# A change to a kernel

A Trainium2 kernel in Tile. Each change is traced through the code before it is run; then its result is given, and at the end why.

## The inputs

From the reference program:

~~~python
D_MODEL = 1024
BATCH = 1
SEQ = 256
DEPTH = 4
N_MIXERS = 4
N_S5_LAYERS = (DEPTH + 3) // 4
N_MLSTM_LAYERS = (DEPTH + 2) // 4
N_FOX_LAYERS = (DEPTH + 1) // 4
N_RWKV_LAYERS = DEPTH // 4
NORM_EPS = 1e-6
D_FF = 4 * D_MODEL
S5_GROUP_CH = 16
S5_GROUPS = D_MODEL // S5_GROUP_CH
S5_STATE = 64
S5_DT_MIN = 1e-3
S5_DT_MAX = 1e-1
M_HEADS = 8
M_V_DIM = D_MODEL // M_HEADS
M_QK_DIM = M_V_DIM // 2
M_CONV = 4
M_CHUNK = 64
M_NORM_EPS = 1e-6
ML_IN = 2 * M_HEADS * M_QK_DIM + 2 * M_HEADS * M_V_DIM + 2 * M_HEADS
F_HEAD_DIM = 64
F_HEADS = D_MODEL // F_HEAD_DIM
F_QBLOCK = 128
F_IN = 4 * F_HEADS * F_HEAD_DIM + F_HEADS
R_HEAD_DIM = 64
R_HEADS = D_MODEL // R_HEAD_DIM
R_DECAY_LORA = int(max(32, round(1.8 * D_MODEL ** 0.5 / 32) * 32))
R_AAA_LORA = int(max(32, round(1.8 * D_MODEL ** 0.5 / 32) * 32))
R_GATE_LORA = int(max(32, round(0.6 * D_MODEL ** 0.8 / 32) * 32))
R_LN_EPS = 64e-5
R_IN = 3 * D_MODEL + R_DECAY_LORA + R_AAA_LORA + R_GATE_LORA
~~~

The reference program's inputs, by name, type and shape:

~~~text
x: float32 [1, 256, 1024]
mlp_norm_g: float32 [4, 1024]
mlp_w_up: float32 [4, 1024, 4096]
mlp_w_down: float32 [4, 4096, 1024]
final_norm_g: float32 [1024]
s5_norm_g: float32 [1, 1024]
s5_a_re: float32 [1, 64, 64]
s5_a_im: float32 [1, 64, 64]
s5_log_dt: float32 [1, 64]
s5_b_re: float32 [1, 64, 64, 16]
s5_b_im: float32 [1, 64, 64, 16]
s5_c_re: float32 [1, 64, 16, 64]
s5_c_im: float32 [1, 64, 16, 64]
s5_d: float32 [1, 1024]
s5_w_glu: float32 [1, 1024, 2048]
s5_b_glu: float32 [1, 2048]
ml_norm_g: float32 [1, 1024]
ml_w_in: float32 [1, 1024, 3088]
ml_conv_w: float32 [1, 4, 1024]
ml_conv_b: float32 [1, 1024]
ml_b_i: float32 [1, 8]
ml_b_f: float32 [1, 8]
ml_head_g: float32 [1, 1024]
ml_w_out: float32 [1, 1024, 1024]
fox_norm_g: float32 [1, 1024]
fox_w_in: float32 [1, 1024, 4112]
fox_b_f: float32 [1, 16]
fox_w_out: float32 [1, 1024, 1024]
rw_norm_g: float32 [1, 1024]
rw_mu: float32 [1, 6, 1024]
rw_w_in: float32 [1, 1024, 3360]
rw_w0: float32 [1, 1024]
rw_w_up: float32 [1, 64, 1024]
rw_a0: float32 [1, 1024]
rw_a_up: float32 [1, 64, 1024]
rw_g_up: float32 [1, 160, 1024]
rw_k_k: float32 [1, 1024]
rw_k_a: float32 [1, 1024]
rw_r_k: float32 [1, 16, 64]
rw_ln_g: float32 [1, 1024]
rw_ln_b: float32 [1, 1024]
rw_w_out: float32 [1, 1024, 1024]
~~~

## The kernel

This version passes the check below. Parts that the changes do not touch are left out, as marked.

~~~python
from contextlib import ExitStack
import numpy as np
import concourse.bass as bass
import concourse.tile as tile
from concourse import mybir
F32 = mybir.dt.float32
F32R = mybir.dt.float32r
U8 = mybir.dt.uint8
AF = mybir.ActivationFunctionType
ALU = mybir.AluOpType
AX = mybir.AxisListType
PSUM = bass.MemoryType.PSUM
D = 1024
T = 256
KT = 8
NEG = -1.0e30
NRAW, NHL = 3, 3
class Event:
    def __init__(self):
        self.at = None
class Clock:
# ... lines 22 to 39 left out
        off, ps = a.bass_ap.offset, ap[0][0]
# ... lines 41 to 44 left out
    def see(self, i):
# ... lines 46 to 103 left out
        elif e == "DVE":
            srcs = [x for x in ins if x.ap and len(list(x.ap)) > 1 and max(m for _, m in list(x.ap)[1:]) > 1]
            two = len(srcs) > 1 or any(bass.MemoryType.PSUM in str(x.bass_ap.space) for x in ins + outs) or op in ("TensorReduce", "BNStats")
# ... lines 107 to 124 left out
class Order:
    def __init__(self, K, stage):
        self.seq, self.tasks = [], {}
        for part in SEQ.get(stage, "").split():
            name, _, n = part.partition("*")
            self.seq += [name] * int(n or 1)
        self.clock = K.clock
    def spawn(self, name, gen, prio=0):
        ev = Event()
        assert name not in self.tasks
        self.tasks[name] = [gen, None, ev, prio, len(self.tasks), self.clock.mark]
        return ev
    def fire(self, ev):
        ev.at = max(self.clock.mark, self.cur)
    def run(self):
        c = self.clock
        free = lambda t: t[1] is None or t[1].at is not None
        while self.tasks:
# ... lines 143 to 148 left out
            else:
                names = [n for n, t in self.tasks.items() if free(t)]
                assert names, "tasks wait for each other"
                ready = [n for n in names if self.tasks[n][5] <= c.now + 0.2]
# ... lines 153 to 166 left out
            elif r is WAIT:
                t[5] = c.mark
SEQ = {
    "s5": (
        "i0*2 t0 w i0*2 t3 t0 v0 t0 u i1*2 i0*2 i1 s0 i0 s0 i0 v1 s0 i1 t2*2 t1*3 b y3 i1 y2 y0 y1 i1 t2 s1 w i2 "
        "v2 i3 y0 i1 i2*3 v3 i3 i2*2 s2 s1*2 i2 t3*2 y0*2 i1 s2 i3 i2 i3*2 s2 y1 b u t3 y1 i3 y1 u y2 y1 w u i3 "
        "y2*3 s3 v3 i3*2 u*2 s3 u s3 y3*2 u*2 w*2 y3 u w u y3 w u*3 w u*3 w*5 u w*3 "),
    "mlstm": (
        "h3 m h1 h0 h2 h4 h5 h6 h7 o0 o1 m*2 g o3 m h3 m h0 g h1 h2 m g h0 h1 h3 h2 o2 m*16 h3 h0 h1 m h0 m h1 m*2 "
        "o0 h2 m h3 h2 m h4 o0 o1 m h7 m h4 h5 h4 m h6 o1 h5*2 h7 o2*2 m h6 o3 m h6 m o3 h7 o0*5 o1*4 o2 o1*2 o2*6 "
        "o3*2 h0 h1 h2 h3 "),
    "fox": (
# ... lines 179 to 190 stand in the diff
    f()
    yield
class Trunk:
    def __init__(self, ctx, tc, i, o):
        self.tc, self.nc, self.i, self.o = tc, tc.nc, i, o
        self.nps, self.tags = 0, ("ps", "pa")
        self.ahead, self.x, self.sq, self.nxt = {}, None, None, None
# ... lines 198 to 204 left out
        self.wraw = P(name="wraw", bufs=NRAW)
        self.whl = P(name="whl", bufs=NHL)
        self.ev = P(name="ev", bufs=2)
        self.sm = P(name="sm", bufs=2)
        self.pacc = P(name="pacc", bufs=1, space=PSUM)
        self.pp = P(name="pp", bufs=2, space=PSUM)
# ... lines 211 to 218 left out
        self.ident = self.const.tile([128, 128], F32, name="ident")
        nc.sync.dma_start(out=self.ident, in_=i["ident"])
        for tt in range(2):
# ... lines 222 to 225 left out
    def ps(self, name="ps", tag=None):
        self.nps += 1
        return self.pp.tile([128, 512], F32, name=name, tag=tag or self.tags[self.nps % len(self.tags)])
    def weights(self, src, pool=None):
# ... lines 230 to 235 left out
        hi = (pool or self.whl).tile([128, D], F32R, name="wh", tag="wh")
        lo = (pool or self.whl).tile([128, D], F32R, name="wl", tag="wl")
# ... lines 238 to 240 left out
        for src in srcs:
            w = self.weights(src)
            self.ahead[(src.tensor.name, src.offset)] = w
    def split(self, hi, lo, src):
        self.nc.scalar.activation(out=hi, in_=src, func=AF.Copy)
        self.nc.vector.tensor_tensor(out=lo, in0=src, in1=hi.bitcast(F32), op=ALU.subtract)
    def turn(self, out, in_, rows):
        ident = self.ident[rows, rows]
# ... lines 249 to 252 left out
    def square(self, tt, n):
        if self.sq is None:
            self.sq = self.sm.tile([128, 2, 2], F32, name="sq", tag="sq")
# ... lines 256 to 258 left out
    def meansq(self):
# ... lines 260 to 264 left out
        sq, self.sq = self.sq, None
        ss = self.sm.tile([128, 2], F32, name="ss", tag="ss")
        nc.vector.tensor_tensor(out=ss, in0=sq[:, 0], in1=sq[:, 1], op=ALU.add)
        ms = self.sm.tile([128, 2], F32, name="ms", tag="ms")
        nc.vector.tensor_scalar(out=ms, in0=ss, scalar1=1.0 / D, scalar2=1e-6, op0=ALU.mult, op1=ALU.add)
        return ms
    def rsqrt(self, out, in_):
        n = in_.shape[-1]
        self.nc.gpsimd.tensor_tensor(out=out, in0=in_, in1=self.mhalf[:, :n], op=ALU.pow)
    def rstd(self):
        ms = self.meansq()
        r = self.sm.tile([128, 2], F32, name="rstd", tag="rstd")
        self.rsqrt(r, ms)
        return r
    def turned(self, n, accs=False):
        ps = []
        for kp in (2 * n, 2 * n + 1):
            p = self.pacc.tile([128, 512], F32, name="xt", tag=f"acc{kp}") if accs else self.ps("xt")
            for j in range(2):
                k = 2 * kp + j
                for tt in range(2):
                    self.nc.tensor.transpose(p[:, j * T + tt * 128:j * T + tt * 128 + 128],
                                             self.h[tt][:, k * 128:(k + 1) * 128], self.ident)
            ps.append(p)
        return ps
# ... lines 290 to 294 left out
        for kp, p in zip((2 * n, 2 * n + 1), self.turned(n, accs)):
# ... lines 296 to 309 left out
    def rstd_row(self, r):
        nc = self.nc
        p = self.ps("rb")
        for tt in range(2):
            d = self.ev.tile([128, 128], F32, name="diag", tag="diag", bufs=2)
            nc.vector.tensor_scalar(out=d, in0=self.ident, scalar1=r[:, tt:tt + 1], scalar2=None, op0=ALU.mult)
            nc.tensor.matmul(p[:, tt * 128:tt * 128 + 128], self.ones[:, :128], d, start=True, stop=True)
        rb = self.xtp.tile([128, T], F32, name="rbc", tag="rbc")
        nc.scalar.copy(out=rb, in_=p[:, :T])
        return rb
    def mmA(self, out, src, xhl):
        nc = self.nc
        wh, wl = self.weights(src)
# ... lines 323 to 328 left out
        p = out[0] if f0 else self.ps("pa")
        for f, src in enumerate(srcs, f0):
# ... lines 331 to 336 left out
        ps = [self.ps("pa") for _ in groups]
# ... lines 338 to 350 left out
    def projN(self, srcs, x, out):
        nc = self.nc
        p = self.pp.tile([128, 512], F32, name="pa", tag="pa", bufs=2)
        for f, src in enumerate(srcs):
            w = self.wraw.tile([128, D], F32, name="w", tag="w")
            nc.sync.dma_start(out=w, in_=src)
            for k in range(KT):
                nc.tensor.matmul(p[:, f * T:(f + 1) * T], w[:, k * 128:(k + 1) * 128], x[:, k],
                                 start=(k == 0), stop=(k == KT - 1))
                if k % 2 and k < KT - 1:
                    yield GO
            if f == len(srcs) - 1:
                out.append(p)
            yield GO
# ... lines 365 to 368 left out
        wh, wl = self.weights(src)
        for tt in range(2):
# ... lines 371 to 379 left out
    def resid(self, acc, tt, n, scale=None):
        nc = self.nc
        hs = self.h[tt][:, n * 512:(n + 1) * 512]
# ... lines 383 to 387 left out
    def tail(self, acc, last, scale=None, pool=None):
        nc = self.nc
        srcs, hi, lo = last
        ws = [self.weights(src, pool) for src in srcs]
        gcol, first, sq = self.nxt
# ... lines 393 to 403 left out
        for tt in range(2):
# ... lines 405 to 417 left out
        od = Order(self, f"mlp{l}")
# ... lines 419 to 428 left out
                hi = self.ev.tile([128, 512], F32R, name="hi", tag="hi")
                lo = self.ev.tile([128, 512], F32R, name="lo", tag="lo")
# ... lines 431 to 458 left out
        for tt in range(2):
# ... lines 460 to 466 left out
        for tt in range(2):
# ... lines 468 to 470 left out
    od = Order(K, "s5")
    R = (slice(0, 64), slice(64, 128))
    with ExitStack() as st:
        P = lambda **k: st.enter_context(K.tc.tile_pool(**k))
        one = P(name="s51", bufs=1)
        dbl = P(name="s52", bufs=2)
# ... lines 477 to 501 left out
        ar, ai = par[:, 0], par[:, 1]
# ... lines 503 to 520 left out
        tmp = one.tile([128, 2, 32, 2], F32, name="tmp")
# ... lines 522 to 556 left out
        rb = K.rstd_row(K.rstd())
        rm = K.ev.tile([128, 64, 4], F32, name="rm", tag="hi")
        rs = one.tile([128, 64], F32, name="rs")
# ... lines 560 to 568 left out
        s4 = [128, 2, 8, 4, 16]
        ang, hi, lo = new("ang"), new("hi"), new("lo")
        bk = 1.5 * 2.0 ** 9
# ... lines 572 to 583 left out
        b3 = lambda a: a.unsqueeze(3).broadcast_to(s4)
        evs = lambda: [Event() for _ in range(4)]
        kt_ev, in_ev, turn_ev, out_ev, scan_ev, y_ev, g_ev = [evs() for _ in range(7)]
# ... lines 587 to 743 left out
            z = K.ev.tile([128, 512], F32, name="z2", tag="s")
# ... lines 745 to 769 left out
            acc1.extend([K.pp.tile([128, 512], F32, name=f"g{n}", tag=("ps", "pa")[n % 2]) for n in range(4)])
# ... lines 771 to 792 left out
        gcol, first, _ = K.nxt
        K.fetch(first[:1])
        for tt in range(2):
# ... lines 796 to 818 left out
def two(a, b):
    return [a[2 * b], a[2 * b + 1]]
def fox(K):
    nc, i = K.nc, K.i
    od = Order(K, "fox")
    with ExitStack() as st:
        P = lambda **k: st.enter_context(K.tc.tile_pool(**k))
        one = P(name="fx1", bufs=1)
        dbl = P(name="fx2", bufs=2)
        xhl = K.xT(VEC["fox_norm_g"])
        r = K.rstd()
        rb = K.rstd_row(r)
        rb2 = rb.unsqueeze(1).broadcast_to([128, 2, T])
        rh = one.tile([128, 2], F32, name="rh")
        nc.vector.tensor_scalar(out=rh, in0=r, scalar1=0.5, scalar2=None, op0=ALU.mult)
        bias = [one.tile([128, 16, 128], F32, name="bias0"), one.tile([128, 16, T], F32, name="bias1")]
# ... lines 835 to 837 left out
        bias_ev, v_ev = Event(), Event()
        pair_ev = [Event() for _ in range(8)]
        gate_ev = [Event() for _ in range(4)]
# ... lines 841 to 855 left out
            pc = K.ps("pc")
# ... lines 857 to 880 left out
                s = K.ps("sc")
# ... lines 882 to 890 left out
                rs = dbl.tile([128, 2], F32, name="rs", tag="rs", bufs=4)
# ... lines 892 to 937 left out
            hi = K.ev.tile([128, 512], F32R, name="hi", tag="hi")
            lo = K.ev.tile([128, 512], F32R, name="lo", tag="lo")
# ... lines 940 to 981 left out
        K.tail(acc, last, pool=P(name="fx3", bufs=2))
def mlstm(K):
    nc, i = K.nc, K.i
    od = Order(K, "mlstm")
    V = VEC
    with ExitStack() as st:
        P = lambda **k: st.enter_context(K.tc.tile_pool(**k))
        one = P(name="ml1", bufs=1)
        dbl = P(name="ml2", bufs=2)
        xhl = K.xT(V["ml_norm_g"])
        r = K.rstd()
        rb = K.rstd_row(r)
# ... lines 994 to 1005 left out
        gate_ev, v_ev = Event(), Event()
# ... lines 1007 to 1089 left out
        def outp(b):
            yield head_ev[2 * b]
            yield head_ev[2 * b + 1]
            mv = dbl.tile([128, 2, 2, 2], F32, name="mv", tag="mv")
            c = dbl.tile([128, 2, 2], F32, name="c", tag="c")
            c2 = dbl.tile([128, 2, 2], F32, name="c2", tag="c2")
            yn = dbl.tile([128, 2, 2, 128], F32, name="yn", tag="yn")
            for j in range(2):
                for tt in range(2):
                    bs = dbl.tile([128, 6], F32, name="bs", tag="bs", bufs=4)
# ... lines 1100 to 1118 left out
            py = K.ps("py")
# ... lines 1120 to 1125 left out
            hi = K.ev.tile([128, 512], F32R, name="hi", tag="hi")
            lo = K.ev.tile([128, 512], F32R, name="lo", tag="lo")
# ... lines 1128 to 1170 left out
        K.tail(acc, last, pool=P(name="ml3", bufs=2))
def rwkv(K):
    nc, i = K.nc, K.i
    od = Order(K, "rwkv")
    V = VEC
    SHAPE4 = [128, 4, 4, 64]
    R = (slice(0, 64), slice(64, 128))
    with ExitStack() as st:
        P = lambda **k: st.enter_context(K.tc.tile_pool(**k))
        one = P(name="rw1", bufs=1)
        dbl = P(name="rw2", bufs=2)
        col = lambda n, c: K.vecs[:, V[n] + c:V[n] + c + 1]
        cst = one.tile([128, 324], F32, name="cst")
        nc.scalar.dma_start(out=cst, in_=i["rw_cst"])
        mask, mask_a, bones, mask_d = cst[:, :128], cst[:, 128:192], cst[:, 192:320], cst[:, 320:324]
# ... lines 1186 to 1188 left out
        up = K.whl.tile([128, D], F32, name="up", tag="wl")
        nc.scalar.dma_start(out=up, in_=i["rw_up"])
        der = one.tile([128, 32], F32, name="der")
        vs = lambda n, w: K.vecs[:, V[n]:V[n] + w]
        nc.vector.tensor_scalar(out=der[:, :24], in0=vs("rw_w0", 24), scalar1=0.5, scalar2=None, op0=ALU.mult)
        nc.vector.tensor_scalar(out=der[:, 24:32], in0=vs("rw_k_a", 8), scalar1=-0.5, scalar2=1.0, op0=ALU.mult, op1=ALU.add)
# ... lines 1195 to 1218 stand in the diff
        X = [one.tile([128, 2, 4, 4, 128], F32, name=f"X{hf}") for hf in range(2)]
        bk, bkT = [None] * 4, [None] * 4
        prod, bv = [None] * 4, [None] * 4
# ... lines 1222 to 1239 stand in the diff
            flat = lambda t: t.rearrange("p a c t -> p (a c t)")
            pw, pq = K.ps("pw", "ps"), K.ps("pq", "ps")
            for j in range(2):
                fs = slice((2 * b + j) * 128, (2 * b + j + 1) * 128)
                nc.tensor.matmul(pw[:, j * T:(j + 1) * T], up[R[0], fs], tw[R[0]], start=True, stop=True)
                nc.tensor.matmul(pq[:, j * T:(j + 1) * T], up[R[1], fs], tw[R[1]], start=True, stop=True)
            ld = t4("ld", tag="s")
            tha = t4("tha", tag="hi")
            for j in range(2):
                js = slice(j * T, (j + 1) * T)
                nc.scalar.activation(out=flat(ld)[:, js], in_=pw[:, js], func=AF.Tanh, scale=0.5, bias=dcol(0, 2 * b + j))
                nc.scalar.activation(out=flat(tha)[:, js], in_=pq[:, js], func=AF.Tanh, scale=0.5, bias=dcol(8, 2 * b + j))
            nc.vector.tensor_scalar(out=ld, in0=ld, scalar1=C, scalar2=C, op0=ALU.mult, op1=ALU.add)
            L = t4("L", tag="hi")
            for j in range(2):
# ... lines 1255 to 1271 stand in the diff
                nc.scalar.activation(out=flat(kr)[:, j * T:(j + 1) * T], in_=pk[:, j * T:(j + 1) * T], func=AF.Identity,
                                     scale=col("rw_k_k", 2 * b + j))
            sq = t4("sq", tag="s")
            nc.scalar.activation(out=sq, in_=kr, func=AF.Square)
            km = one.tile([128, 2, 4, 64], F32, name="km", tag="pb", bufs=4)
            for j in range(2):
                nc.scalar.activation(out=km[:, j], in_=tha[:, j], func=AF.Identity, scale=dcol(16, 2 * b + j),
                                     bias=dcol(24, 2 * b + j))
            nc.vector.tensor_tensor(out=km, in0=km, in1=pk4, op=ALU.mult)
            for e in range(2):
                nc.vector.tensor_tensor(out=bk[b][R[e], :, :, 1 - e], in0=km[R[e]], in1=E2[R[e]], op=ALU.mult)
            tmp["km", b] = km
            def rest():
                yield WAIT
                pn = K.ps("pn", "ps")
                nc.tensor.matmul(pn, bones, flat(sq), start=True, stop=True)
                rn = t4("rn", tag="s")
                nc.vector.tensor_scalar(out=flat(rn), in0=pn, scalar1=1e-24, scalar2=None, op0=ALU.max)
                nc.scalar.activation(out=rn, in_=rn, func=AF.Ln)
                nc.scalar.activation(out=rn, in_=rn, func=AF.Exp, scale=-0.5)
                yield WAIT
                nc.vector.tensor_tensor(out=kr, in0=kr, in1=rn, op=ALU.mult)
                nc.vector.scalar_tensor_tensor(out=tha, in0=tha, scalar=1.0, in1=kr, op0=ALU.add, op1=ALU.mult)
                for e in range(2):
                    nc.vector.scalar_tensor_tensor(out=X[hf][R[e], e, ps0, :, :64], in0=kr[R[e]], scalar=-1.0,
# ... lines 1297 to 1305 stand in the diff
            yield from K.projN(two(i["rw_r"], b), xr, out)
            pr = out[0].rearrange("p (a c t) -> p a c t", a=2, c=4)
            E1, km = tmp.pop(("E1", b)), tmp.pop(("km", b))
            for e in range(2):
                nc.vector.tensor_tensor(out=X[hf][R[e], e, ps0, :, 64:], in0=pr[R[e]], in1=E1[R[e], :, :, 1:], op=ALU.mult)
            prod[b] = km
# ... lines 1312 to 1319 stand in the diff
            yield from K.projN(two(i["rw_v"], b), xv, out)
            vt = K.ev.tile([128, 2, 4, 64], F32, name="vt", tag="s")
            nc.scalar.copy(out=vt.rearrange("p a c t -> p (a c t)"), in_=out[0])
            def rest():
                yield WAIT
                pb = K.ps("pb", "ps")
                nc.tensor.matmul(pb, bones, prod[b].rearrange("p a c t -> p (a c t)"), start=True, stop=True)
                pv = K.ps("pv", "ps").rearrange("p (a d e t) -> p a d e t", a=2, d=2, e=2)
                for a in range(2):
                    for d in range(2):
                        nc.tensor.transpose(pv[:, a, d].rearrange("p e t -> p (e t)"),
                                            vt[:, a, 2 * d:2 * d + 2].rearrange("p c t -> p (c t)"), K.ident)
                for e in range(2):
                    for f in range(2):
                        nc.scalar.copy(out=sv[R[1 - e], hf, e, p0:p0 + 2].rearrange("p a (d f) t -> p a d f t", f=2)[:, :, :, f],
                                       in_=pv[R[f], :, :, e])
                bv[b] = prod[b].rearrange("p a c t -> p a (c t)")
                nc.vector.tensor_tensor(out=prod[b].rearrange("p a c t -> p (a c t)"), in0=pb,
                                        in1=vt.rearrange("p a c t -> p (a c t)"), op=ALU.mult)
# ... lines 1339 to 1368 stand in the diff
            for q in range(4):
                src, m = u3(ar)[:, :, 16 * q:16 * q + 16], mask_d[:, q:q + 1]
                if q == 0:
                    nc.vector.tensor_scalar(out=cp, in0=src, scalar1=m, scalar2=None, op0=ALU.mult)
                else:
                    nc.vector.scalar_tensor_tensor(out=cp, in0=src, scalar=m, in1=cp, op0=ALU.mult, op1=ALU.add)
            ad = K.dram.tile([16, 8, 16, 16], F32, name=f"rw_a{hf}")
            yield WAIT
            nc.scalar.dma_start(out=ad.rearrange("s d u t -> d s (u t)"), in_=cp.rearrange("p u t -> p (u t)"))
# ... lines 1378 to 1392 stand in the diff
            nc.gpsimd.memset(yx, 0.0)
            nc.gpsimd.memset(yx.rearrange("p c m t -> p (c m t)")[:, ::33], 1.0)
            yield WAIT
            for t in range(1, 16):
                nc.vector.tensor_tensor(out=pd[:, :t, :t], in0=yb[:, :t, :t],
                                        in1=blk[:, :t, t].unsqueeze(1).broadcast_to([128, t, t]), op=ALU.mult)
                nc.vector.tensor_reduce(out=yb[:, :t, t], in_=pd[:, :t, :t], axis=AX.X, op=ALU.add)
            nc.vector.tensor_copy(out=xb, in_=yb.rearrange("p c t -> p t c"))
            dd = K.dram.tile([16, 8, 16, 2, 16], F32, name=f"rw_y{hf}")
            yield WAIT
# ... lines 1403 to 1409 left out
            for g in range(2):
                aus.append(dbl.tile([128, 8, 64], F32, name="au", tag="zs", bufs=3))
                nc.vector.tensor_tensor(out=aus[g], in0=u3(ar)[:, 8 * g:8 * g + 8],
                                        in1=mask_a.unsqueeze(1).broadcast_to([128, 8, 64]), op=ALU.mult)
            yield WAIT
            Y, Xt = q4("Y", "Y"), q4("Xt", "Xt", 1)
            Yt[hf] = Y
            Yu, Xu, Ru = u3(Y), u3(Xt), u3(ar)
            nc.vector.tensor_tensor(out=Xu.rearrange("p u (q t) -> p u q t", q=4),
                                    in0=cmp[:, :, 1].unsqueeze(2).broadcast_to([128, 16, 4, 16]),
                                    in1=mask_d.unsqueeze(1).unsqueeze(3).broadcast_to([128, 16, 4, 16]), op=ALU.mult)
            for q in range(4):
                nc.scalar.activation(out=Yu[:, :, 16 * q:16 * q + 16], in_=cmp[:, :, 0], func=AF.Copy,
                                     scale=mask_d[:, q:q + 1])
            yield WAIT
# ... lines 1425 to 1439 stand in the diff
                for u in range(8):
                    for e in range(2):
                        nc.tensor.matmul(dy[R[e], u], zs[R[e], u], Yu[R[e], 8 * g + u], start=True, stop=True)
                nc.vector.tensor_tensor(out=Xu[:, us], in0=Xu[:, us], in1=dx_, op=ALU.add)
# ... lines 1444 to 1450 stand in the diff
                    nc.tensor.matmul(z[o + 32:o + 64, u], Ru[o:o + 32, u, 32:], Xu[o:o + 32, u, :32], start=True, stop=True,
                                     tile_position=(o, o + 32))
            zs = dbl.tile([128, 16, 32], F32, name="zs", tag="zs", bufs=3)
            for e in range(2):
# ... lines 1455 to 1461 stand in the diff
                    nc.tensor.matmul(dy[o:o + 32, u], zs[o + 32:o + 64, u], Yu[o + 32:o + 64, u, 32:], start=True, stop=True,
                                     tile_position=(o + 32, o))
            for e in range(2):
                o = 64 * e
# ... lines 1466 to 1574 stand in the diff
            if b < 3:
                yield from K.down(acc, two(i["rw_out"], b), hi, lo, b == 0, False)
# ... lines 1577 to 1583 stand in the diff
            xk = mix(2, 0)
            out = []
# ... lines 1586 to 1613 stand in the diff
            out_ev.append(od.spawn(f"o{b}", outp(b), 1))
        od.run()
# ... lines 1616 to 1618 left out
for _n, _c in (("mlp_norm_g", 32), ("fox_norm_g", 8), ("fox_b_f", 1),
               ("ml_norm_g", 8), ("ml_conv_w", 32), ("ml_conv_b", 8), ("ml_b_if", 1), ("ml_head_g", 8),
               ("rw_norm_g", 8), ("rw_mu", 48), ("rw_w0", 8), ("rw_a0", 8), ("rw_k_a", 8), ("rw_k_k", 8), ("rw_r_k", 8),
               ("rw_ln_g", 8), ("rw_ln_b", 8)):
# ... lines 1623 to 1703 left out
    same = (g2[:, None] == g2) & (hh[:, None] == hh)
# ... lines 1705 to 1737 left out
        K = Trunk(ctx, tc, i, o)
        for s, after in zip(stages, stages[1:] + [None]):
# ... lines 1740 to 1758 left out
~~~

## The check

Each version is built for the chip and then run in the instruction-level simulator with its race detector on. The run must end, and the outputs must be finite and agree with the reference within bounds. A version can fail by a data race, a semaphore race, a deadlock, NaN or inf, wrong values, a read of memory that it has not written, or a refusal by the build. The simulator fills memory that was never written with NaN and refuses most reads of bytes that still belong to an earlier tile. Tile gives a tile its slot at its first write; tiles of one tag take their slots in the order in which the code first writes them, while other ready work may be reordered; a deadlock over slots is found when the kernel is built. The race detector takes semaphore waits and drains, with what follows from them, as order. Queue order serves between TensorE's matmuls and transposes, except in the row-tile case below; on another engine it does not order a compute instruction's write after an earlier compute instruction's read, whatever the distance. It also counts as data races, when nothing orders them, two engines on one PSUM bank and 32-partition quadrant, reads included; two matmuls from different row tiles of one tiling mode into one bank and quadrant; and two Pool instructions in which different Q7 cores both read or both write the same 16 partitions, the cores being counted from each operand's start partition. A wait on an engine's compute instruction covers its earlier compute instructions. Most reads of SBUF or PSUM bytes last written under another tensor's name are refused, padding included.

## Change 1, to the kernel above

~~~diff
--- before.py
+++ after.py
@@ -179,12 +179,6 @@
         "m*18 o1 m*3 o3 m*2 g*2 m*2 o2 m a0 m o0 a2 a1 m g a0 a2 m a3 a0 m*2 a1 m a2 a1 a4 m a0 m*2 a2 m a3 m a4 "
         "o1 m a1 a4 a7 a3 o0 o1 a3 a5 o2 a7 m a7 o0 a7 o0 a5 o0 a5*2 o0 m o2 o0 a6 o1*3 m a6 o1*2 a6 o3 a6 m a4 o1 "
         "o3 o2*6 o3*2 "),
-    "rwkv": (
-        "m*3 i1 c o1 o3 i0 o0 m*5 o2 m*10 k0 m*8 k0 g k0*2 m*11 k1 m*7 k1*3 m*4 i0 m i0 m*13 i0*3 k2*2 i0 k2*2 "
-        "m*19 i0 m*2 i0 m*3 i0*4 m k3 m k3 m i0 i1 k3*2 i1*2 i0 i1 m i0 m*2 i1 m i1 i0*2 m i1 v0*2 m v0 m*2 i1 m*2 "
-        "i1 m i1 m*2 i1 i0 m*2 i0 i1*3 m v1 i0*2 v1 i1 m i0 m*2 v1 m i1 i0 c i1*2 m*3 i1*3 m*2 i1 v2 i1 v2 m v3 v2 "
-        "v3 i1 v3 c*7 m c*2 n0*2 n1 c*2 n1 c n2 m c m n3 n2 n3 o1 m*2 o0 o3 o2 g*6 o1 o0 o3 o0*5 o1*5 o2 o1 o2*6 "
-        "o3*2 "),
 }
 GO, WAIT = "go", "wait"
 def one_step(f):
@@ -1195,24 +1189,33 @@
         dcol = lambda o, c: der[:, o + c:o + c + 1]
         xn = [K.whl.tile([128, 4, T], F32, name=f"xn{n}", tag="wh") for n in range(2)]
         dx = [K.whl.tile([128, 4, T], F32, name=f"dx{n}", tag="wl") for n in range(2)]
-        rb = K.rstd_row(K.rstd())
-        for kp in range(KT // 2):
-            if kp % 2 == 0:
-                xts = K.turned(kp // 2)
-            p = xts[kp % 2]
-            n, k0 = kp // 2, 2 * (kp % 2)
-            for j in range(2):
-                nc.vector.scalar_tensor_tensor(out=xn[n][:, k0 + j], in0=p[:, j * T:(j + 1) * T],
-                                               scalar=col("rw_norm_g", 2 * kp + j), in1=rb, op0=ALU.mult, op1=ALU.mult)
-            x = xn[n][:, k0:k0 + 2]
-            nc.scalar.mul(dx[n][:, k0:k0 + 2, :1], x[:, :, :1], -1.0)
-            nc.vector.tensor_tensor(out=dx[n][:, k0:k0 + 2, 1:], in0=x[:, :, :T - 1], in1=x[:, :, 1:], op=ALU.subtract)
         xm = K.xtp.tile([128, 2, KT, T], F32, name="xm", tag="xhl")
-        def mix(n, dst):
-            for k in range(KT):
+        def mix(n, dst, ks=range(KT)):
+            for k in ks:
                 nc.vector.scalar_tensor_tensor(out=xm[:, dst, k], in0=dx[k // 4][:, k % 4], scalar=col("rw_mu", n * KT + k),
                                                in1=xn[k // 4][:, k % 4], op0=ALU.mult, op1=ALU.add)
             return xm[:, dst]
+        rr = K.rstd()
+        hn = [[K.ev.tile([128, 512], F32, name="hn", tag=("r", "hi")[n]) for tt in range(2)] for n in range(2)]
+        for n in range(2):
+            hs = slice(n * 512, (n + 1) * 512)
+            nc.scalar.activation(out=hn[n][0], in_=K.h[0][:, hs], func=AF.Copy, scale=rr[:, 0:1])
+            nc.vector.tensor_scalar(out=hn[n][1], in0=K.h[1][:, hs], scalar1=rr[:, 1:2], scalar2=None, op0=ALU.mult)
+        for kp in range(KT // 2):
+            n, k0 = kp // 2, 2 * (kp % 2)
+            p = K.ps("xt")
+            for j in range(2):
+                for tt in range(2):
+                    nc.tensor.transpose(p[:, j * T + tt * 128:j * T + tt * 128 + 128],
+                                        hn[n][tt][:, (k0 + j) * 128:(k0 + j + 1) * 128], K.ident)
+            for j in range(2):
+                nc.scalar.activation(out=xn[n][:, k0 + j], in_=p[:, j * T:(j + 1) * T], func=AF.Copy,
+                                     scale=col("rw_norm_g", 2 * kp + j))
+            x = xn[n][:, k0:k0 + 2]
+            nc.vector.tensor_scalar(out=dx[n][:, k0:k0 + 2, :1], in0=x[:, :, :1], scalar1=-1.0, scalar2=None, op0=ALU.mult)
+            nc.vector.tensor_tensor(out=dx[n][:, k0:k0 + 2, 1:], in0=x[:, :, :T - 1], in1=x[:, :, 1:], op=ALU.subtract)
+            mix(1, 0, (2 * kp, 2 * kp + 1))
+        xw = xm[:, 0]
         tw = one.tile([128, T], F32, name="tw")
         sg = [one.tile([128, T], F32, name="sg0"), one.tile([32, T], F32, name="sg1")]
         eL = one.tile([128, 8, 4], F32, name="eL")
@@ -1222,18 +1225,23 @@
         sv = one.tile([128, 2, 2, 4, 4, 64], F32, name="sv")
         for e in range(2):
             nc.gpsimd.memset(sv[R[e], :, e, :, 0, :], 0.0)
-        ready = [Event(), Event()]
+        r_ev = [Event() for _ in range(4)]
         v_ev = [Event() for _ in range(4)]
         t_ev, f_ev = [Event(), Event()], Event()
-        y_ev = Event()
+        u_ev = [Event() for _ in range(4)]
         g_ev = Event()
-        yn, rbm, Yt = [None] * 2, [None] * 2, [None] * 2
+        yp, yu, Yt = [None] * 4, [None] * 4, [None] * 2
+        cen = one.tile([128, 128], F32, name="cen")
+        nc.vector.scalar_tensor_tensor(out=cen, in0=bones, scalar=-1.0 / 64, in1=K.ident, op0=ALU.mult, op1=ALU.add)
+        eps = one.tile([128, 1], F32, name="eps")
+        nc.gpsimd.memset(eps, 64e-5)
         C = -0.5 * float(np.exp(-0.5))
-        tmp, kks = {}, []
+        tmp, kks = {}, [Event() for _ in range(4)]
         q4 = lambda n, t, bufs=2: one.tile(SHAPE4, F32, name=n, tag=t, bufs=bufs)
+        rbm = [q4("rb", "rb") for _ in range(2)]
         bank = lambda n, k: K.pacc.tile([128, 512], F32, name=n, tag=f"acc{k}")
         u3 = lambda t: t.rearrange("p a c t -> p (a c) t")
-        def k_part(b, xk):
+        def k_part(b, pk):
             hf, ps0 = b // 2, slice(2 * (b % 2), 2 * (b % 2) + 2)
             bk[b] = one.tile([128, 2, 4, 2, 64], F32, name="bk", tag="bk", bufs=5)
             t4 = lambda n, **k: K.ev.tile([128, 2, 4, 64], F32, name=n, **k)
@@ -1255,17 +1263,13 @@
                 js = slice(j * T, (j + 1) * T)
                 nc.vector.tensor_tensor_scan(out=flat(L)[:, js], data0=reset.rearrange("p a t -> p (a t)"),
                                              data1=flat(ld)[:, js], initial=0.0, op0=ALU.mult, op1=ALU.add)
-            E1 = dbl.tile([128, 2, 4, 65], F32, name="E1", tag="E1")
+            E1 = dbl.tile([128, 2, 4, 65], F32, name="E1", tag="E1", bufs=4)
             nc.gpsimd.memset(E1[:, :, :, 0:1], 1.0)
             nc.scalar.activation(out=E1[:, :, :, 1:], in_=L, func=AF.Exp)
             E2 = t4("E2", tag="lo")
             nc.scalar.activation(out=E2, in_=L, func=AF.Exp, scale=-1.0)
             nc.scalar.copy(out=eL[:, 2 * b:2 * b + 2], in_=E1[:, :, :, 64])
             tmp["E1", b] = E1
-            yield GO
-            out = []
-            yield from K.projN(two(i["rw_k"], b), xk, out)
-            pk = out[0]
             pk4 = pk.rearrange("p (a c t) -> p a c t", a=2, c=4)
             kr = t4("kr", tag="lo")
             for j in range(2):
@@ -1297,9 +1301,9 @@
                                                    in1=E1[R[e], :, :, :64], op0=ALU.mult, op1=ALU.mult)
                     nc.vector.scalar_tensor_tensor(out=bk[b][R[e], :, :, e], in0=tha[R[e]], scalar=0.5, in1=E2[R[e]],
                                                    op0=ALU.mult, op1=ALU.mult)
+                od.fire(kks[b])
                 yield GO
-            tmp["kk", b] = od.spawn(f"k{b}", rest())
-            kks.append(tmp["kk", b])
+            od.spawn(f"k{b}", rest())
         def r_part(b, xr):
             hf, ps0 = b // 2, slice(2 * (b % 2), 2 * (b % 2) + 2)
             out = []
@@ -1312,8 +1316,7 @@
             for j in range(2):
                 nc.vector.scalar_tensor_tensor(out=prod[b][:, j], in0=pr[:, j], scalar=col("rw_r_k", 2 * b + j), in1=km[:, j],
                                                op0=ALU.mult, op1=ALU.mult)
-            if b % 2:
-                od.fire(ready[hf])
+            od.fire(r_ev[b])
         def v_part(b, xv):
             hf, p0 = b // 2, 2 * (b % 2)
             out = []
@@ -1339,30 +1342,49 @@
                 od.fire(v_ev[b])
                 yield GO
             od.spawn(f"v{b}", rest())
+        def products(b, ms, ts):
+            x, p0 = X[b // 2], 2 * (b % 2)
+            ms = [m.rearrange("p (a c t) -> p a c t", a=2, c=4) for m in ms]
+            for p in range(2):
+                for c in range(4):
+                    for e in range(2):
+                        nc.tensor.matmul(ms[e][:, p, c], bk[b][R[e], p, c].rearrange("p a t -> p (a t)"),
+                                         x[R[e], e, p0 + p, c, ts], start=True, stop=True)
+            for e in range(2):
+                kr = R[1 - e]
+                nc.vector.tensor_tensor(out=x[kr, e, p0:p0 + 2, :, ts], in0=ms[e][kr],
+                                        in1=mask[kr, ts].unsqueeze(1).unsqueeze(1).broadcast_to([64, 2, 4, 64]), op=ALU.mult)
+            return ms
+        def rmul(b):
+            yield r_ev[b]
+            yield kks[b]
+            hf, p0 = b // 2, 2 * (b % 2)
+            ms = products(b, [K.ps("mr", "ps") for e in range(2)], slice(64, 128))
+            for e in range(2):
+                nc.scalar.copy(out=rbm[hf][R[e], p0:p0 + 2], in_=ms[e][R[e]])
+            yield WAIT
+            for e in range(2):
+                rb_ = rbm[hf][R[e], p0:p0 + 2].rearrange("p a c t -> p (a c) t")
+                nc.gpsimd.affine_select(out=rb_, in_=rb_, pattern=[[0, 8], [1, 64]], compare_op=ALU.is_ge, fill=0.0,
+                                        base=0, channel_multiplier=-1)
+            bkT[b] = one.tile([128, 2, 2, 4, 64], F32, name="bkT", tag="bk", bufs=5)
+            for p in range(2):
+                t = K.ps("bt", "ps").rearrange("p (c e t) -> p c e t", c=4, e=2)
+                for c in range(4):
+                    nc.tensor.transpose(t[:, c].rearrange("p e t -> p (e t)"),
+                                        bk[b][:, p, c].rearrange("p a t -> p (a t)"), K.ident)
+                nc.scalar.copy(out=bkT[b][:, :, p].rearrange("p e c t -> p c e t"), in_=t)
+                yield GO
         def inner(hf):
-            yield ready[hf]
-            for ev in kks[2 * hf:2 * hf + 2]:
-                yield ev
             x = X[hf]
             ar = q4("araw", "ar")
-            rb_ = rbm[hf] = q4("rb", "rb")
-            for p in range(4):
-                ms = [bank(f"m{hf}", 2 * (p % 2) + e).rearrange("p (c t) -> p c t", c=4) for e in range(2)]
-                for c in range(4):
-                    for e in range(2):
-                        nc.tensor.matmul(ms[e][:, c], bk[2 * hf + p // 2][R[e], p % 2, c].rearrange("p a t -> p (a t)"),
-                                         x[R[e], e, p, c], start=True, stop=True)
+            for b in (2 * hf, 2 * hf + 1):
+                yield kks[b]
+                ms = products(b, [bank(f"m{hf}", 2 * (b % 2) + e) for e in range(2)], slice(0, 64))
+                p0 = 2 * (b % 2)
                 for e in range(2):
-                    m = ms[e]
-                    kr, br = R[1 - e], R[e]
-                    nc.scalar.copy(out=ar[br, p], in_=m[br, :, :64])
-                    nc.vector.tensor_tensor(out=x[kr, e, p], in0=m[kr], in1=mask[kr].unsqueeze(1).broadcast_to([64, 4, 128]),
-                                            op=ALU.mult)
-                    nc.scalar.copy(out=rb_[br, p], in_=m[br, :, 64:])
-                yield WAIT if p % 2 else GO
-            for e in range(2):
-                nc.gpsimd.affine_select(out=u3(rb_)[R[e]], in_=u3(rb_)[R[e]], pattern=[[0, 16], [1, 64]],
-                                        compare_op=ALU.is_ge, fill=0.0, base=0, channel_multiplier=-1)
+                    nc.scalar.copy(out=ar[R[e], p0:p0 + 2], in_=ms[e][R[e]])
+                yield WAIT
             if hf:
                 yield f_ev
             cp = one.tile([128, 16, 16], F32, name="cp", tag="pd")
@@ -1378,15 +1400,6 @@
             blk = one.tile([128, 16, 16], F32, name="blk")
             yield WAIT
             nc.scalar.dma_start(out=blk, in_=ad.rearrange("s d u t -> (d u) s t"))
-            for b in (2 * hf, 2 * hf + 1):
-                bkT[b] = one.tile([128, 2, 2, 4, 64], F32, name="bkT", tag="bk", bufs=5)
-                for p in range(2):
-                    t = bank(f"bt{hf}", 2 * hf + p).rearrange("p (c e t) -> p c e t", c=4, e=2)
-                    for c in range(4):
-                        nc.tensor.transpose(t[:, c].rearrange("p e t -> p (e t)"),
-                                            bk[b][:, p, c].rearrange("p a t -> p (a t)"), K.ident)
-                    nc.scalar.copy(out=bkT[b][:, :, p].rearrange("p e c t -> p c e t"), in_=t)
-                    yield GO
             yx = K.ev.tile([128, 16, 2, 16], F32, name="yx", tag="r")
             yb, xb = yx[:, :, 0], yx[:, :, 1]
             pd = one.tile([128, 16, 16], F32, name="pd", tag="pd")
@@ -1425,15 +1438,15 @@
             for g in range(2):
                 us = slice(8 * g, 8 * g + 8)
                 au = aus[g]
-                z = bank(f"z{hf}", 2 * hf).rearrange("p (u t) -> p u t", u=8)
+                z = bank(f"z{hf}", 2).rearrange("p (u t) -> p u t", u=8)
                 for u in range(8):
                     for e in range(2):
                         nc.tensor.matmul(z[R[e], u], au[R[e], u], Xu[R[e], 8 * g + u], start=True, stop=True)
                 zs = dbl.tile([128, 8, 64], F32, name="zs", tag="zs", bufs=3)
                 nc.scalar.copy(out=zs, in_=z)
                 yield WAIT
-                dx_ = bank(f"dx{hf}", 2 * hf + 1).rearrange("p (u t) -> p u t", u=8)
-                dy = bank(f"dy{hf}", 2 * hf).rearrange("p (u t) -> p u t", u=8)
+                dx_ = bank(f"dx{hf}", 3).rearrange("p (u t) -> p u t", u=8)
+                dy = bank(f"dy{hf}", 2).rearrange("p (u t) -> p u t", u=8)
                 for u in range(8):
                     for e in range(2):
                         nc.tensor.matmul(dx_[R[e], u], Yu[R[e], 8 * g + u], zs[R[e], u], start=True, stop=True)
@@ -1444,7 +1457,7 @@
                 nc.vector.tensor_tensor(out=Yu[:, us], in0=Yu[:, us], in1=dy, op=ALU.add)
                 yield GO
             yield WAIT
-            z = bank(f"z2{hf}", 2 * hf).rearrange("p (u t) -> p u t", u=16)
+            z = bank(f"z2{hf}", 2).rearrange("p (u t) -> p u t", u=16)
             for u in range(16):
                 for e in range(2):
                     o = 64 * e
@@ -1455,7 +1468,7 @@
                 o = 64 * e
                 nc.scalar.copy(out=zs[o + 32:o + 64], in_=z[o + 32:o + 64])
             yield WAIT
-            dy = bank(f"dy2{hf}", 2 * hf + 1).rearrange("p (u t) -> p u t", u=16)
+            dy = bank(f"dy2{hf}", 3).rearrange("p (u t) -> p u t", u=16)
             for u in range(16):
                 for e in range(2):
                     o = 64 * e
@@ -1466,109 +1479,110 @@
                 nc.scalar.copy(out=Yu[o:o + 32, :, 32:], in_=dy[o:o + 32])
             yield WAIT
             od.fire(t_ev[hf])
-        def over():
-            for ev in t_ev + v_ev:
+        def over(hf):
+            for ev in (t_ev[hf], *v_ev[2 * hf:2 * hf + 2], *rms[2 * hf:2 * hf + 2]):
                 yield ev
-            pairs = [(hf, p, e) for hf in range(2) for p in range(4) for e in range(2)]
-            for hf in range(2):
-                yn[hf] = q4("yn", "ar")
+            if hf:
+                yield g_ev
+            pairs = [(p, e) for p in range(4) for e in range(2)]
+            w = bank(f"ov{hf}", 2 * hf).rearrange("p (g a t) -> p g a t", g=2, a=4)
+            rhs = K.ev.tile([128, 2, 4, 64], F32, name="rh", tag="lo")
+            scs = K.ev.tile([128, 2, 4, 64], F32, name="sc", tag="hi")
+            for j in range(2):
+                yp[2 * hf + j] = K.pp.tile([128, 512], F32, name="pa", tag="pa", bufs=2) if hf else bank("y", 1 + 2 * j)
+            y4 = [yp[2 * hf + j].rearrange("p (a c t) -> p a c t", a=2, c=4) for j in range(2)]
+            s4 = lambda e, c: sv[R[e], hf, e, :, c, :]
             sc = None
-            bk8 = lambda n, k: bank(n, k).rearrange("p (a b) -> p a b", a=8)
             for c in range(4):
-                b1, b2 = bk8("b1", 0), bk8("b2", 2 + c % 2)
-                for hf, p, e in pairs:
-                    nc.tensor.matmul(b1[R[e], 4 * hf + p], X[hf][:, e, p, c, :64], sv[:, hf, e, p, c], start=True, stop=True)
-                rh = K.ev.tile([128, 8, 64], F32, name="rh", tag="lo")
+                b1, b3 = w[:, 0], w[:, 1]
+                for p, e in pairs:
+                    nc.tensor.matmul(b1[R[e], p], X[hf][:, e, p, c, :64], sv[:, hf, e, p, c], start=True, stop=True)
+                rh = rhs[:, c % 2]
                 nc.scalar.copy(out=rh, in_=b1)
-                for hf, p, e in pairs:
-                    nc.tensor.matmul(b2[R[e], 4 * hf + p], X[hf][:, e, p, c, 64:], sv[:, hf, e, p, c], start=(hf + p == 0), stop=False)
+                for p, e in pairs:
+                    nc.tensor.matmul(y4[p // 2][R[e], p % 2, c], sv[:, hf, e, p, c], X[hf][:, e, p, c, 64:],
+                                     start=(c == 0 and p % 2 == 0), stop=False)
                 yield WAIT
-                b3 = bk8("b3", 1)
-                for hf, p, e in pairs:
-                    nc.tensor.matmul(b3[R[e], 4 * hf + p], Yt[hf][R[e], p, c], rh[R[e], 4 * hf + p], start=True, stop=True)
-                s8 = lambda e, c: sv[R[e], :, e, :, c, :]
-                b8 = lambda t: t.rearrange("p (h a) t -> p h a t", h=2)
-                nc.scalar.copy(out=s8(0, c), in_=b8(b3[R[0]]))
-                nc.vector.tensor_copy(out=s8(1, c), in_=b8(b3[R[1]]))
+                for p, e in pairs:
+                    nc.tensor.matmul(b3[R[e], p], Yt[hf][R[e], p, c], rh[R[e], p], start=True, stop=True)
+                nc.scalar.copy(out=s4(0, c), in_=b3[R[0]])
+                nc.vector.tensor_copy(out=s4(1, c), in_=b3[R[1]])
                 yield WAIT
                 if c < 3:
-                    b4 = bk8("b4", 0)
-                    for hf, p, e in pairs:
-                        nc.tensor.matmul(b4[R[e], 4 * hf + p], bkT[2 * hf + p // 2][:, e, p % 2, c], sv[:, hf, e, p, c], start=True, stop=True)
-                    eb = eL[:, :, c].unsqueeze(2).broadcast_to([128, 8, 64])
-                    sn = K.ev.tile([128, 8, 64], F32, name="sc", tag="s")
-                    src = b4
+                    for p, e in pairs:
+                        nc.tensor.matmul(b1[R[e], p], bkT[2 * hf + p // 2][:, e, p % 2, c], sv[:, hf, e, p, c], start=True, stop=True)
+                    eb = eL[:, 4 * hf:4 * hf + 4, c].unsqueeze(2).broadcast_to([128, 4, 64])
+                    src = b1
                     if sc is not None:
-                        nc.vector.tensor_tensor(out=sc, in0=sc, in1=b4, op=ALU.add)
+                        nc.vector.tensor_tensor(out=sc, in0=sc, in1=b1, op=ALU.add)
                         src = sc
                     for e in range(2):
-                        nc.vector.tensor_tensor(out=s8(e, c + 1), in0=b8(src[R[e]]), in1=b8(eb[R[e]]), op=ALU.mult)
+                        nc.vector.tensor_tensor(out=s4(e, c + 1), in0=src[R[e]], in1=eb[R[e]], op=ALU.mult)
                     if c < 2:
+                        sn = scs[:, c]
                         nc.vector.tensor_tensor(out=sn, in0=src, in1=eb, op=ALU.mult)
                         sc = sn
-                for hf, p, e in pairs:
-                    nc.tensor.matmul(b2[R[e], 4 * hf + p], rbm[hf][R[e], p, c], sv[R[e], hf, e, p, c], start=False, stop=(hf * 4 + p == 7))
-                od.spawn(f"n{c}", norm(c, b2))
+                for p, e in pairs:
+                    nc.tensor.matmul(y4[p // 2][R[e], p % 2, c], sv[R[e], hf, e, p, c], rbm[hf][R[e], p, c],
+                                     start=False, stop=(c == 3 and p % 2 == 1))
                 yield WAIT
-        def norm(c, b2):
-            mv = dbl.tile([128, 8, 2], F32, name="mv", tag="mv")
-            for p in range(8):
-                bs = dbl.tile([128, 6], F32, name="bs", tag="bs", bufs=4)
-                nc.vector.bn_stats(out=bs, in_=b2[:, p])
-                nc.vector.bn_aggr(out=mv[:, p], in_=bs)
-            rs = dbl.tile([128, 8], F32, name="rs", tag="rs")
-            nb = dbl.tile([128, 8], F32, name="nb", tag="nb")
-            nc.vector.tensor_scalar(out=rs, in0=mv[:, :, 1], scalar1=64e-5, scalar2=None, op0=ALU.add)
-            K.rsqrt(rs, rs)
-            yield WAIT
-            nc.vector.scalar_tensor_tensor(out=nb, in0=mv[:, :, 0], scalar=-1.0, in1=rs, op0=ALU.mult, op1=ALU.mult)
-            for p in range(8):
-                nc.scalar.activation(out=yn[p // 4][:, p % 4, c], in_=b2[:, p], func=AF.Identity, scale=rs[:, p:p + 1],
-                                     bias=nb[:, p:p + 1])
-            if c == 3:
-                od.fire(y_ev)
+            od.spawn(f"n{hf}", norm(hf), 1)
+        def norm(hf):
+            bs = (2 * hf, 2 * hf + 1)
+            ev = lambda n, t: K.ev.tile([128, 512], F32, name=n, tag=t)
+            pc, sq, rs = {}, {}, {}
+            yield gate_ev
+            for b in bs:
+                yb = ev("yb", "r")
+                nc.scalar.copy(out=yb, in_=yp[b])
+                yield WAIT
+                pc[b] = K.pp.tile([128, 512], F32, name="pa", tag="pa", bufs=2) if hf else bank("pc", 1 + 2 * (b % 2))
+                nc.tensor.matmul(pc[b], cen, yb, start=True, stop=True)
+                sq[b] = ev("sq", "s")
+                nc.scalar.activation(out=sq[b], in_=pc[b], func=AF.Square, scale=0.125)
+                yield WAIT
+            for b in bs:
+                pv = K.ps("pn", "ps")
+                nc.tensor.matmul(pv, bones, sq[b], start=True, stop=True)
+                rs[b] = ev("rs", "s")
+                nc.scalar.activation(out=rs[b], in_=pv, func=AF.Ln, bias=eps)
+            yield WAIT
+            for b in bs:
+                nc.scalar.activation(out=rs[b], in_=rs[b], func=AF.Exp, scale=-0.5)
+            for b in bs:
+                u = yu[b] = ev("yu", "r")
+                nc.vector.tensor_tensor(out=u, in0=pc[b], in1=rs[b], op=ALU.mult)
+                nc.vector.tensor_tensor(out=u, in0=u, in1=gates[b].rearrange("p a t -> p (a t)"), op=ALU.mult)
+                nc.vector.tensor_tensor(out=u, in0=u, in1=bv[b].rearrange("p a t -> p (a t)"), op=ALU.add)
+                od.fire(u_ev[b])
+                yield WAIT
         acc, last = [], []
-        gates = [None] * 4
+        gates, gup = [None] * 4, []
         def gate():
             yield g_ev
-            gup = [one.tile([128, D], F32, name="gup", tag="bk", bufs=5) for _ in range(2)]
-            nc.scalar.dma_start(out=gup[0], in_=i["rw_g_up"][:128])
-            nc.scalar.dma_start(out=gup[1][:32], in_=i["rw_g_up"][128:])
-            yield WAIT
+            for ev in v_ev:
+                yield ev
             for b in range(4):
                 pg = K.ps("pg", "ps")
+                gates[b] = xm[:, 0, 2 * b:2 * b + 2]
                 for j in range(2):
                     fs = slice((2 * b + j) * 128, (2 * b + j + 1) * 128)
-                    nc.tensor.matmul(pg[:, j * T:(j + 1) * T], gup[0][:, fs], sg[0], start=True, stop=False)
-                    nc.tensor.matmul(pg[:, j * T:(j + 1) * T], gup[1][:32, fs], sg[1], start=False, stop=True)
-                gates[b] = xm[:, b // 2, 4 * (b % 2):4 * (b % 2) + 2]
-                nc.scalar.copy(out=gates[b], in_=pg.rearrange("p (a t) -> p a t", a=2))
+                    js = slice(j * T, (j + 1) * T)
+                    nc.tensor.matmul(pg[:, js], gup[0][:, fs], sg[0], start=True, stop=False)
+                    nc.tensor.matmul(pg[:, js], gup[1][:32, fs], sg[1], start=False, stop=True)
+                for j in range(2):
+                    js = slice(j * T, (j + 1) * T)
+                    nc.scalar.activation(out=gates[b][:, j], in_=pg[:, js], func=AF.Copy, scale=col("rw_ln_g", 2 * b + j))
+                    nc.vector.scalar_tensor_tensor(out=bv[b][:, j], in0=bv[b][:, j], scalar=col("rw_ln_b", 2 * b + j),
+                                                   in1=pg[:, js], op0=ALU.add, op1=ALU.mult)
                 yield GO
         def outp(b):
-            hf = b // 2
-            yield y_ev
-            yield gate_ev
+            yield u_ev[b]
             if b:
                 yield out_ev[b - 1]
-            py = K.ps("py", "ps").rearrange("p (a d e t) -> p a d e t", a=2, d=2, e=2)
-            for a in range(2):
-                for d in range(2):
-                    nc.tensor.transpose(py[:, a, d].rearrange("p e t -> p (e t)"),
-                                        yn[hf][:, 2 * (b % 2) + a, 2 * d:2 * d + 2].rearrange("p c t -> p (c t)"), K.ident)
-            y = K.ev.tile([128, 512], F32, name="y", tag="r")
-            y6 = y.rearrange("p (a d f t) -> p a d f t", a=2, d=2, f=2)
-            for j in range(2):
-                js = slice(j * T, (j + 1) * T)
-                for e in range(2):
-                    for f in range(2):
-                        nc.scalar.activation(out=y6[R[e], j, :, f], in_=py[R[f], j, :, e], func=AF.Identity,
-                                             scale=col("rw_ln_g", 2 * b + j)[R[e]], bias=col("rw_ln_b", 2 * b + j)[R[e]])
-            nc.vector.tensor_tensor(out=y, in0=y, in1=bv[b].rearrange("p a t -> p (a t)"), op=ALU.add)
-            nc.vector.tensor_tensor(out=y.rearrange("p (a t) -> p a t", a=2), in0=y.rearrange("p (a t) -> p a t", a=2),
-                                    in1=gates[b], op=ALU.mult)
             hi = K.ev.tile([128, 512], F32R, name="hi", tag="hi")
             lo = K.ev.tile([128, 512], F32R, name="lo", tag="lo")
-            K.split(hi, lo, y)
+            K.split(hi, lo, yu[b])
             yield WAIT
             if not acc:
                 acc.extend(K.accs())
@@ -1577,7 +1591,7 @@
             else:
                 last.extend((two(i["rw_out"], b), hi, lo))
         def main():
-            xw, xa = mix(1, 0), mix(4, 1)
+            xa = mix(4, 1)
             out = []
             yield from K.projN([i["rw_wl"]], xw, out)
             nc.scalar.activation(out=tw[R[0]], in_=out[0][R[0], :T], func=AF.Tanh)
@@ -1586,28 +1600,37 @@
             yield from K.projN([i["rw_al"]], xa, out)
             nc.scalar.copy(out=tw[R[1]], in_=out[0][R[0], :T])
             xr = mix(0, 1)
+            out = []
+            yield from K.projN(two(i["rw_k"], 0), xk, out)
             for b in range(4):
-                if b:
-                    yield tmp.pop(("kk", b - 1))
-                yield from k_part(b, xk)
-                if b == 3:
-                    xv = mix(3, 0)
+                k_part(b, out[b])
+                yield GO
+                if b < 3:
+                    yield from K.projN(two(i["rw_k"], b + 1), xk, out)
+                    yield kks[b]
+            xv = mix(3, 0)
+            for b in range(4):
                 yield from r_part(b, xr)
+            xg = mix(5, 1)
             for b in range(4):
                 yield from v_part(b, xv)
-                if b == 0:
-                    xg = mix(5, 1)
             out = []
             yield from K.projN([i["rw_gl"][n] for n in range(2)], xg, out)
             for n, t in enumerate(sg):
                 rows = t.shape[0]
                 nc.scalar.activation(out=t, in_=out[0][:rows, n * T:(n + 1) * T], func=AF.Tanh, scale=0.5)
                 nc.vector.tensor_scalar(out=t, in0=t, scalar1=0.5, scalar2=0.5, op0=ALU.mult, op1=ALU.add)
+            for n in range(2):
+                gup.append(K.wraw.tile([128, D], F32, name="w", tag="w"))
+                rows = sg[n].shape[0]
+                nc.sync.dma_start(out=gup[n][:rows], in_=i["rw_g_up"][128 * n:128 * n + rows])
             od.fire(g_ev)
         od.spawn("m", main(), 2)
         for hf in range(2):
             od.spawn(f"i{hf}", inner(hf), 1 - hf)
-        od.spawn("c", over(), 0)
+        rms = [od.spawn(f"r{b}", rmul(b), 1) for b in range(4)]
+        for hf in range(2):
+            od.spawn(f"c{hf}", over(hf), 0)
         gate_ev = od.spawn("g", gate(), 2)
         out_ev = []
         for b in range(4):
~~~

### Trace

1. The hunks, in order.
 - SEQ loses "rwkv", so `SEQ.get(stage, "")` gives an empty list.
 - Prologue: `rstd_row` and `turned` go. `hn` (ev tags "r", "hi") is transposed into `K.ps("xt")`, and `mix(1, 0, ...)` fills xm[:,0] piecewise.
 - New events r_ev, u_ev and the kks list; new `cen` and `eps`; `rbm` is made early under tag "rb".
 - `k_part` takes a finished pk; E1 gets bufs=4; `rest` fires kks[b].
 - `products` and `rmul` are new. `rmul` uses tag "ps", affine_select and bkT. `inner` computes only columns 0:64, then uses banks 2 and 3.
 - `over` and `norm` run per half. y is accumulated as [v, t] in acc1/acc3 (half 0) or "pa" (half 1).
 - `gate` scales by ln_g; gup moves to wraw; `outp` splits yu[b]; `main` is reordered.

2. Prologue. hn[0] takes two "r" slots and hn[1] two "hi" slots, of 2 each. Each hn tile is 512 wide, and `(k0 + j) * 128` reaches 384:512, so it stays inside. The row scale by rr per token precedes the transpose, and norm_g per channel follows it, which gives the old product. For kp=0, xn[0][:,0:2] and dx[0][:,0:2] are written before mix over ks (0,1). For kp=3, k0=2 and n=1 give k=6,7, again written just before. The whole of xm[:,0] is written before `projN([i["rw_wl"]], xw, out)`. `mix(2, 0)` overwrites it only after that projection in code. Nothing unwritten is read.

3. k_part as a plain function. Does a stray yield make it a generator, so that the call does nothing? Its own yields are removed, and the rest are inside `rest`. pk is out[b]; `out` grows by one per projN call, so out[3] exists when b=3. At most pk(b) and one successor share the two "pa" slots. pk is read only in the function body, before the next successor. E1 and km live until r_part: four E1 with bufs=4, four km with tag "pb" bufs=4. Closed by those counts.

4. Event kks. `od.fire(kks[b])` follows the X and bk writes. main does not await kks[3], but `inner(1)` and `rmul(3)` do. r_ev[b] is fired after the X[..., 64:] writes, and `rmul` awaits both events. Tile itself tracks the data, but a reader traced too early would be wrong; here none is.

5. products. `ms` is [128, 2, 4, 64], 512 fp32, one bank. Row tile e=0 writes ms[0] and row tile e=1 writes ms[1], which are different banks, so no cross-row-tile conflict. Halves 0:64 (inner) and 64:128 (rmul) together cover the old 128 columns, mask slices included. The copy of ms[e][R[e]] and the multiply from ms[e][R[1-e]] touch different quadrants, and Tile orders same-bank pairs. `affine_select` works on 8 rows of 64 with base 0 and multiplier -1, the old triangle. Its input and output share a start partition, and R[0] and R[1] are disjoint.

6. The tag "bk", 5 slots. main writes bk[0..3] before any r_ev, so bkT[0] takes slot five and bkT[1..3] need bk releases. Readers of bk[0] are inner(0) and rmul(0). Can bkT[3] wait on something that waits on it? In order it needs bk[2] free, read by rmul(2) and by inner(1)'s first products, which await only kks[2]. Those products use acc0/acc1 after inner(0)'s and need neither "ps" nor bkT. gup no longer takes a bk slot. No cycle appears.

7. over, numerically. For c=0: b1 is X^T sv, rh copied, b3 = Y^T rh, then sv's R[e] rows are overwritten. The y matmul reading the old state stands before that copy. After it, the rbm term adds sv[R[e]] (lhsT [s,v]) by rb [s,t], giving [v,t]. The first y term has lhsT sv and rhs X[..., 64:], also [v,t]. Transposition is consistent.

8. has_written in y. Each y bank holds p%2 in {0,1} and c in 0..3. `start=(c == 0 and p % 2 == 0)` fires for e=0 (quadrants 0,1) and e=1 (quadrants 2,3). The Trainium skill's PSUM page says that start clears the bits of the whole bank on the written quadrants. All other regions therefore overwrite first and accumulate second. Middle trip c=2, p=3: bit clear, overwrite, then rbm adds. No second start touches that bank on the same quadrants. In w the starts clear only bits; b1 and b3 are complete single matmuls, so their data survives.

9. sc carries. c=0: sn=scs[:,0]. c=1: sc=scs[:,0] adds b1, sn=scs[:,1]. c=2: sc=scs[:,1] adds b1, no sn. Every slice is written before it is read; eL is sliced 4*hf:4*hf+4.

10. norm. cen = I - bones/64 is symmetric and gives centred values. (0.125·pc)² summed by bones is the variance; eps 64e-5 sits inside Ln, and Exp(-0.5) follows. pc·rs·(gate·g) + (bv + ln_b)·gate equals the old formula. Partition is channel, free is (a, c, t), matching gates and bv. gates live in xm[:,0], overwritten after g_ev, when the xv projections are traced. Each DVE multiply has one PSUM input at most.

11. Slots "r" and "pa". norm(0): yb, yb, then yu, yu, each yb freed through the pc matmul. yb(2) needs yu[0] freed by outp(0)'s split, whose hi/lo slots need only scs and rhs of over(0). With hf=1, yp[2] and yp[3] fill "pa"; pc[2] follows the copy of yp[2]. main's "pa" use is over, since over(1) awaits g_ev. This closes.

12. acc banks. over(0) holds acc3 (yp[1]) until norm(0) copies it, while inner(1) wants acc3 for dx_. norm(0) waits on gate, hence main and the v tasks, none of which waits on inner(1). So this costs time only. A harder question: could outp(0)'s `K.accs()` be written before over(1)'s w (acc2)? That would hold acc2 for sums needing over(1), a cycle. over(1) awaits g_ev and t_ev[1]; outp(0) needs g_ev, the whole gate, over(0) and norm(0). inner(1) starts far earlier, at kks[2]. The chosen order depends on lines of Order.run left out; printed dependencies favour over(1) first without forcing it.

13. gup and space. gup takes two of three "w" slots after the last projN; gate's reads are traced before outp's weights. Only [:32] of gup[1] is written and read. E1 adds 2·2080 = 4160 B and cen 512 B, against removed small tiles; the total cannot be formed.

14. Weighing. Arithmetic, PSUM bits and slot counts close. The riskiest new access is the y accumulation spanning four chunks in one bank, closed by `start=(c == 0 and p % 2 == 0)`. The residual risk is the acc-bank order of step 12, and space. A pass is the forecast.

Verdict before the run: it passes the check (chance of passing: 77 in 100).

### Result

The version deadlocked.

~~~text
DeadlockException: Deadlock detected!
Tile wh_11468 (needed by I-11470, InstActivation from kernel.py::239) is waiting for a slot of tag 'wh' (without tag= or offset=, a tile's tag is its name) of pool 'whl' (bufs=3); all of that tag's slots are held by wh_11410, wh_11428, wh_11450.
Tile w_11528 (needed by I-11529, InstDMACopy from kernel.py::229) is waiting for a slot of tag 'w' (without tag= or offset=, a tile's tag is its name) of pool 'wraw' (bufs=3); all of that tag's slots are held by w_11466, w_11488, w_11506.
Tile pn_11372 (needed by I-11373, InstMatmult from kernel.py::1546) is waiting for a slot of tag 'ps' of pool 'pp' (bufs=2); all of that tag's slots are held by pn_11364, pn_11368.
Tile rs_11366 (needed by I-11367, InstActivation from kernel.py::1548) is waiting for a slot of tag 's' of pool 'ev' (bufs=2); all of that tag's slots are held by sq_11350, sq_11362.
If the tiles on a line above must be live at the same time, raise bufs= for their tag or give some of them another tag.
  line 1778, in kernel: with tile.TileContext(nc) as tc:
~~~

## Trying a fix

The names and numbers fit `norm(0)` and `norm(1)` traced alternately, both released by `gate_ev`. Counting one number per tile and per instruction, `pn_11364`, `rs_11366` and `pn_11368` belong to `norm(0)`, while `sq_11350`, `sq_11362` and `pn_11372` belong to `norm(1)`. Both "s" slots hold the second half's squares. `rs_11366` needs one; `sq_11350` leaves only after the matmul into `pn_11372`; that needs a "ps" slot; both hold `norm(0)` sums whose only readers write `rs` tiles. This closes the cycle. The "wh" and "w" lines are likely projection work stalled behind it. The change's per-half `norm` tasks, sharing two-slot tags, set it off. A repair must keep the halves apart: `u_ev[1]` marks `norm(0)`'s last write. Another buffer would leave the four `yb` and `yu` tiles interleaved.

~~~diff
--- before.py
+++ after.py
@@ -1532,4 +1532,6 @@
             ev = lambda n, t: K.ev.tile([128, 512], F32, name=n, tag=t)
             pc, sq, rs = {}, {}, {}
+            if hf:
+                yield u_ev[1]
             yield gate_ev
             for b in bs:
~~~

With `norm(1)` traced after `yu[1]`, each `rs` of the first half inherits a slot from its own half's `sq`, and `pn` drains. The second half's `yb` tiles then wait for `yu[0]` and `yu[1]`, freed by the splits of `outp(0)` and `outp(1)`, which do not await `norm(1)`. No extra space is used. The remaining risk is a later deadlock in the left-out `down` or a race that the failed build hid. Chance of passing: 72 in 100.

The patched version passed the check.

The run confirms that tracing `norm(1)` after `u_ev[1]` removes the deadlock, and no race followed; nothing was run on a chip. The ids show two norms traced in turn; that `norm(0)` is the first of the two, like the reading of the "wh" and "w" lines, rests on left-out code. "A repair must keep the halves apart" is too strong: `rs` under another tag with enough slots would break the same cycle. The patch cures the fault; it gives up tracing the two norms in turn.

## Why change 1 failed

The rule is the stated one: a slot is given at a tile's first write, in code order within a tag. Two tasks traced in turn therefore share a tag's slots in the order of their alternation, whatever each task would need alone.

One norm alone fits: each `sq` is read by its `pn` matmul before an `rs` takes its slot. Before the change `norm` kept its statistics in tags of `dbl` and read the finished `b2` bank, so it tied no "s" slot to a "ps" slot.

On a chip. The build stops while the instructions are being ordered, so no program exists and nothing reaches a chip.

The trace in hindsight. Step 11 failed. Its slot count covered "r" and "pa", with a word on the "hi" and "lo" slots, and took "norm(0): yb, yb, then yu, yu" as an uninterrupted run. It never counted `sq[b] = ev("sq", "s")`, `rs[b] = ev("rs", "s")` and `K.ps("pn", "ps")`. Step 10 checked only the arithmetic of those lines.

The print shows that both norms open with the same `yield gate_ev`, have the same priority 1, and yield WAIT between `sq` tiles. No event linked them. Since `over(1)` waits for `g_ev`, and `gate` waits for that and all `v_ev`, `norm(0)` can still be pending or under way when `norm(1)` is spawned.

Step 12 looked for a cycle on acc2 instead. The patched version leaves that code as it was and built, so the cycle did not arise in its order. Because of the tags that step 11 left out, step 14's "slot counts close" was false.

To carry over. When a change lets two tasks, or two instances of one task, that draw on the same tags be traced in turn, look for an event that orders them. If none does, count every tag's slots for the interleaved emission, following who frees each slot across both SBUF and PSUM tags.
